# A change to a kernel

A Trainium2 kernel in Tile. Each change is traced through the code before it is run; then its result is given, and at the end why.

## The inputs

From the reference program:

~~~python
D_MODEL = 1024
BATCH = 1
SEQ = 256
DEPTH = 1
HEAD_DIM = 64
N_GROUPS = 4
GROUP_WIDTH = D_MODEL // N_GROUPS
H_FOX = GROUP_WIDTH // HEAD_DIM
H_DIFF = GROUP_WIDTH // HEAD_DIM
DIFF_QK_DIM = HEAD_DIM // 2
H_DSA = GROUP_WIDTH // HEAD_DIM
H_IDX = 4
D_IDX = 64
K_SEL_MAX = 256
CONV_CH = GROUP_WIDTH
CONV_WIDTH = 31
Q_BLOCK = 128
NUM_BUCKETS = 32
MAX_DISTANCE = 128
N_BIAS_HEADS = H_DIFF + H_DSA
N_EXPERTS = 32
TOP_K = 4
D_FF = D_MODEL
SWIGLU_LIMIT = 7.0
SWIGLU_ALPHA = 1.702
FORGET_BIAS_INIT = 4.0
DEEPNORM_ALPHA = (2 * DEPTH) ** 0.25
DEEPNORM_BETA = (8 * DEPTH) ** -0.25
LN_EPS = 1e-5
IN_WIDTHS = (GROUP_WIDTH, GROUP_WIDTH, GROUP_WIDTH, H_FOX,
             GROUP_WIDTH, GROUP_WIDTH, GROUP_WIDTH,
             GROUP_WIDTH, GROUP_WIDTH, GROUP_WIDTH, H_IDX * D_IDX, D_IDX, H_IDX,
             2 * CONV_CH)
N_IN = sum(IN_WIDTHS)
SPLIT_POINTS = tuple(sum(IN_WIDTHS[:i + 1]) for i in range(len(IN_WIDTHS) - 1))
V_SLOTS = (2, 6, 9)
F_SLOT = 3
~~~

The reference program's inputs, by name, type and shape:

~~~text
x: float32 [1, 256, 1024]
rel_bias: float32 [32, 8]
w_in: float32 [1, 1024, 3144]
forget_b: float32 [1, 4]
diff_lambda: float32 [1, 4, 32]
diff_norm_g: float32 [1, 64]
conv_w: float32 [1, 31, 256]
conv_b: float32 [1, 256]
conv_ln_g: float32 [1, 256]
conv_ln_b: float32 [1, 256]
w_out: float32 [1, 1024, 1024]
ln1_g: float32 [1, 1024]
ln1_b: float32 [1, 1024]
router_w: float32 [1, 1024, 32]
router_b: float32 [1, 32]
w_gu: float32 [1, 32, 1024, 2048]
b_gu: float32 [1, 32, 2048]
w_down: float32 [1, 32, 1024, 1024]
b_down: float32 [1, 32, 1024]
ln2_g: float32 [1, 1024]
ln2_b: float32 [1, 1024]
~~~

## The kernel

This version passes the check below. Parts that the changes do not touch are left out, as marked.

~~~python
import math
from contextlib import ExitStack
import numpy as np
import concourse.bass as bass
import concourse.tile as tile
from concourse import mybir
from concourse.bass import ds
import concourse._compat as _compat
def _warn_once_fixed(msg, *args, **kwargs):
    pass
_compat.warn_once_per_call_stack = _warn_once_fixed
_compat.log.warn_once_per_call_stack = _warn_once_fixed
try:
    bass.log.warn_once_per_call_stack = _warn_once_fixed
except Exception:
    pass
F32 = mybir.dt.float32
F32R = mybir.dt.float32r
I32 = mybir.dt.int32
AF = mybir.ActivationFunctionType
OP = mybir.AluOpType
AX = mybir.AxisListType
PSUM = bass.MemoryType.PSUM
PE, DVE, ACT, SP = (mybir.EngineType.PE, mybir.EngineType.DVE, mybir.EngineType.Activation,
                    mybir.EngineType.SP)
L, D, E, SLOTS = 256, 1024, 32, 32
ALPHA = 2 ** 0.25
EPS = 1e-5
LAMBDA_INIT = 0.8 - 0.6 * math.exp(0.0)
NEG = -1e30
BIG = 3e38
RING = 16
SLOT = 2048
KEEP = 6
CT = 16
WARM = 8
WARM3 = 8
WARM4 = 2
LARGE = 5
UPS = ((0, 2), (2, 4), (4, 8))
DOWNS = ((0, 1), (2, 3))
_W = (256, 256, 256, 4, 256, 256, 256, 256, 256, 256, 256, 64, 4, 512)
_N = ("fq", "fk", "fv", "ff", "dq", "dk", "dv", "sq", "sk", "sv", "iq", "ik", "iw", "cu")
_OFF = {n: (sum(_W[:i]), w) for i, (n, w) in enumerate(zip(_N, _W))}
CHUNKS = (("iq",), ("ik", "iw", "ff"), ("cu", 0), ("cu", 1), ("dq",), ("dk",), ("dv",), ("sq",), ("sk",), ("sv",),
          ("fq",), ("fk",), ("fv",))
def _cols(c):
    if len(c) == 2:
        o = _OFF[c[0]][0] + 256 * c[1]
        return [(o, 256)]
    return [_OFF[n] for n in c]
CW = [sum(w for _, w in _cols(c)) for c in CHUNKS]
NWI = len(CHUNKS)
_STAY = [("ident", 128), ("ones", 128), ("strict", 128), ("iota", 128), ("krow", 32), ("kcol", 2), ("sigma", 32),
         ("rep", 128), ("qmask", 4), ("half", 1), ("g1", 8), ("b1", 8)]
_FIRST = [("tri", 128), ("tri1", 128), ("causal", 256), ("hmask", 2), ("fb", 4), ("rb", 32), ("lam", 128), ("dng", 1),
          ("cw", 62), ("cb", 2), ("clg", 2), ("clb", 2), ("rw", 256)]
PK, PKW = {}, []
for _i, _l in enumerate((_STAY, _FIRST)):
    _o = 0
    for _n, _w in _l:
# ... lines 62 to 64 left out
SIGMA = [0, 13, 25, 17, 8, 19, 4, 18, 24, 6, 16, 7, 15, 3, 21, 11, 10, 1, 26, 22, 28, 5, 14, 20, 2, 23, 9, 27, 12, 29, 30, 31]
NPASS = [-(-min(L, 4 * L // max(1, _r)) // 32) for _r in SIGMA]
def _buckets():
    n = np.arange(L)
    nf = np.maximum(n, 1).astype(np.float32)
    large = 16 + (np.log(nf / np.float32(16)) / np.float32(math.log(128 / 16)) * np.float32(16)).astype(np.int32)
    return np.where(n < 16, n, np.minimum(large, 31))
def layout(x, rel_bias, w_in, forget_b, diff_lambda, diff_norm_g, conv_w, conv_b, conv_ln_g, conv_ln_b,
           w_out, ln1_g, ln1_b, router_w, router_b, w_gu, b_gu, w_down, b_down, ln2_g, ln2_b):
    f = np.float32
    A = {}
    A["xt"] = np.ascontiguousarray(x[0].T.reshape(8, 128, L).transpose(1, 0, 2))
    A["xs"] = np.ascontiguousarray(x[0].reshape(2, 128, D).transpose(1, 0, 2))
    for i, c in enumerate(CHUNKS):
        w = np.concatenate([w_in[0][:, o:o + n] for o, n in _cols(c)], axis=1)
        A[f"wi{i}"] = np.ascontiguousarray(w.reshape(8, 128, CW[i]).transpose(1, 0, 2)).reshape(128, 8 * CW[i])
# ... lines 81 to 91 left out
    P = {}
# ... lines 93 to 97 left out
    P["causal"] = np.where(k[None] <= i[:, None] + 128, 0.0, NEG).astype(f)
    P["ones"] = P["tri1"] = np.ones((128, 128), f)
    e = np.arange(E)
    key = np.where(e < 1, 1e5, -e)
# ... lines 102 to 108 left out
    P["fb"] = np.broadcast_to(forget_b, (128, 4))
    P["rb"] = np.broadcast_to(router_b, (128, 32))
    P["lam"] = np.broadcast_to(diff_lambda.reshape(1, 128), (128, 128))
    P["dng"] = np.tile(diff_norm_g[0], 2)[:, None]
    P["cw"] = conv_w[0].T.reshape(2, 128, 31).transpose(1, 0, 2).reshape(128, 62)
    for n, a in (("cb", conv_b), ("clg", conv_ln_g), ("clb", conv_ln_b)):
        P[n] = a[0].reshape(2, 128).T
    P["g1"] = ln1_g[0].reshape(8, 128).T
    P["b1"] = ln1_b[0].reshape(8, 128).T
    P["rw"] = router_w[0].reshape(8, 128, 32).transpose(1, 0, 2).reshape(128, 256)
    for n, l in (("pk0", _STAY), ("pk1", _FIRST)):
        A[n] = np.ascontiguousarray(np.concatenate([np.asarray(P[m], f) for m, _ in l], axis=1))
# ... lines 121 to 125 left out
def body(ctx, tc, nc, A, out, dbg=None):
    pk_p = ctx.enter_context(tc.tile_pool(name="pk", bufs=1))
    ring = ctx.enter_context(tc.tile_pool(name="ring", bufs=1))
    ps = ctx.enter_context(tc.tile_pool(name="ps", bufs=1, space=PSUM))
    ctx.enter_context(tc.manual_schedule())
    free_slots = list(range(RING))
    V, S, T, G = nc.vector, nc.scalar, nc.tensor, nc.gpsimd
    def dump(name, t):
        if dbg and name in dbg:
            nc.sync.dma_start(dbg[name], t)
    def bank(tag, shape, name=None):
        return ps.tile(shape, F32, name=name or tag, tag=tag)
    srcs = [(A[f"wi{i}"], 8 * CW[i]) for i in range(NWI)] + [(A["wo"][c], SLOT) for c in range(4)]
    srcs += [(A["we"][0, c], SLOT) for c in range(12)]
    tiles, fixed, where = [], {}, {}
    def slot(name="s", stay=False):
        i = free_slots.pop(0)
        t = fixed.get(i)
        if t is None:
            t = ring.tile([128, SLOT], F32, name=f"{name}{len(where)}", tag=f"w{i}")
            if stay:
                fixed[i] = t
        where[id(t)] = i, t
        return t
    def prefetch(keep, most=32):
        while len(free_slots) > keep and len(tiles) < min(len(srcs), most):
            src, w = srcs[len(tiles)]
            t = slot("w", len(tiles) >= NWI + 4)
            nc.sync.dma_start(t[:, :w], src)
            tiles.append(t)
    def free(*ts, keep=KEEP):
        free_slots.extend(where[id(t)][0] for t in ts)
        prefetch(keep)
    pk = [pk_p.tile([128, PKW[0]], F32, name="pk0")]
    def par(n, m=None):
        i, o, w = PK[n]
        return pk[i][:, o:o + (m or w)]
    ident = par("ident")
    bgs = [pk_p.tile([128, 512], F32, name=f"bg{i}") for i in range(2)]
    bd = pk_p.tile([128, 256], F32, name="bd")
    R1 = pk_p.tile([128, 2, 32], F32, name="R1")
    gates = pk_p.tile([128, 2, 32], F32, name="gates")
    fe = ExitStack()
    fp = fe.enter_context(tc.tile_pool(name="fe", bufs=1))
    fw = fe.enter_context(tc.tile_pool(name="few", bufs=2))
    xt = fp.tile([128, 8, L], F32, name="xt", tag="xt")
    xhl = [slot(), slot()]
    xh, xl = [t.rearrange("p (k n) -> p k n", k=8) for t in xhl]
    t5 = fp.tile([128, 8, L], F32, name="t5", tag="t5")
    tiles.append(slot("w"))
    for k in range(0, 8, 2):
        nc.sync.dma_start(xt[:, k:k + 2], A["xt"][:, k:k + 2])
        nc.sync.dma_start(tiles[0][:, k * 256:k * 256 + 512], A["wi0"][:, k * 256:k * 256 + 512])
    prefetch(KEEP, 3)
    pk.append(fp.tile([128, PKW[1]], F32, name="pk1"))
    for i in range(2):
        nc.sync.dma_start(pk[i], A[f"pk{i}"])
    prefetch(KEEP, 6)
    nc.sync.dma_start(t5, A["t5"])
    prefetch(KEEP)
    nc.scalar.dma_start(bd, A["bd"])
    def warm(tag, n, t=ident):
        p = bank(tag, [128, 128], "warm")
        for _ in range(n):
            T.matmul(p, t, t, start=True, stop=True)
    zero = fp.tile([128, 128], F32, name="zero", tag="sg")
    V.memset(zero, 0.0)
    warm("b7", WARM, zero)
    def rsqrt(t):
        G.tensor_tensor(t, t, par("half").to_broadcast(list(t.shape)), op=OP.pow)
    def R(t):
        return t.bitcast(F32R)
    def split(hi, lo, src):
        S.activation(R(hi), src, AF.Copy)
        V.tensor_tensor(R(lo), src, hi, op=OP.subtract)
    def mm3(o, l, r, first, last):
        for i, (x, y) in enumerate(((0, 0), (0, 1), (1, 0))):
            T.matmul(o, R(l[x]), R(r[y]), start=first and i == 0, stop=last and i == 2)
    for a in (0, 4):
        split(xh[:, a:a + 4], xl[:, a:a + 4], xt[:, a:a + 4])
    W, hi = {}, {}
    def view(t, c):
        return t[:, :8 * CW[c] if c < NWI else SLOT].rearrange("p (k n) -> p k n", k=8 if c < NWI else 2)
    def prep_hi(c):
        hi[c] = [slot("h")]
        S.activation(R(view(hi[c][0], c)), view(tiles[c], c), AF.Copy)
    def prep_lo(c, eng=V):
        hi[c].append(slot("l"))
        W[c] = [view(t, c) for t in hi[c]]
        eng.tensor_tensor(R(W[c][1]), view(tiles[c], c), W[c][0], op=OP.subtract)
        free(tiles[c], keep=KEEP)
    def prep(c, eng=V):
        prep_hi(c)
        prep_lo(c, eng)
    def done(c, keep=KEEP):
        free(*hi.get(c, [tiles[c]]), keep=keep)
    def projT(c, tag, rows=(128, 128)):
        p = bank(tag, [128, len(rows), L], "pj")
        for b, n in enumerate(rows):
            for k in range(8):
                o = slice(b * 128, b * 128 + n)
                if c in W:
                    mm3(p[:n, b], [w[:, k, o] for w in W[c]], (xh[:, k], xl[:, k]), k == 0, k == 7)
                else:
                    T.matmul(p[:n, b], view(tiles[c], c)[:, k, o], xt[:, k], start=k == 0, stop=k == 7)
        return p
    def projR(c, p, tbs=(0, 1)):
        for tb in tbs:
            s = slice(tb * 128, tb * 128 + 128)
            for k in range(8):
                mm3(p[:, tb], (xh[:, k, s], xl[:, k, s]), [w[:, k] for w in W[c]], k == 0, k == 7)
    def evac(name, p, scale=1.0, tag=None):
        t = fp.tile([128, 2, 256], F32, name=name, tag=tag or name)
        S.activation(t, p, AF.Copy, scale=scale)
        return t
    mx = fp.tile([128, 4, 2, 4], F32, name="mx")
    sm = fp.tile([128, 4, 2, 4], F32, name="sm")
    def soft(gi, qb, srcs_, biases):
        kl = 128 * (qb + 1)
        Pt = fw.tile([128, 4, L], F32, name="Pt", tag="Pt", bufs=3)
        m = mx[:, gi, qb]
        s = sm[:, gi, qb]
        for i in range(4):
            V.tensor_tensor_reduce(Pt[:, i, :kl], srcs_[i], biases[i], 1.0, -BIG, OP.add, OP.max, m[:, i:i + 1])
        V.tensor_scalar(m, m, -1.0, None, op0=OP.mult)
        for i in range(4):
            S.activation(Pt[:, i, :kl], Pt[:, i, :kl], AF.Exp, bias=m[:, i:i + 1], accum_out=s[:, i:i + 1])
        return Pt, s
    def soft64(gi, qb, pp, biasf):
        return soft(gi, qb, [pp(h) for h in range(4)], [biasf(h) for h in range(4)])
    def norm64(Ps, qb):
        kl = 128 * (qb + 1)
        Pt, s = Ps
        V.reciprocal(s, s)
        for h in range(4):
            V.tensor_scalar(Pt[:, h, :kl], Pt[:, h, :kl], s[:, h:h + 1], None, op0=OP.mult)
        return Pt
    def scores64(q, k, qb, tags, extra=None):
        kl = 128 * (qb + 1)
        p = [bank(t, [128, 2, kl], "sc") for t in tags]
        for h in range(4):
            r = slice(64 * (h % 2), 64 * (h % 2) + 64)
            T.matmul(p[h % 2][:, h // 2], q[r, h // 2, qb * 128:qb * 128 + 128], k[r, h // 2, :kl], start=True,
                     stop=extra is None)
            if extra is not None:
                extra(p[h % 2][:, h // 2], h, qb)
        return lambda h: p[h % 2][:, h // 2]
    def transp(P, qb, PT, tags):
        if qb == 0:
            p = bank(tags[0], [128, 4, 128], "tp")
            for h in range(4):
                T.transpose(p[:, h], P[:, h, :128], ident)
            S.activation(PT[:, :, 0], p, AF.Copy)
        else:
            for hp in range(2):
                p = bank(tags[hp], [128, 2, 2, 128], "tp")
                for a in range(2):
                    for kb in range(2):
                        T.transpose(p[:, a, kb], P[:, 2 * hp + a, kb * 128:kb * 128 + 128], ident)
                S.activation(PT[:, 2 * hp:2 * hp + 2, 1:3], p, AF.Copy)
    def pt_tile():
        t = slot()
        return t, t[:, :1536].rearrange("p (h b n) -> p h b n", h=4, b=3)
    def pv(PT, v, tag):
        py = bank(tag, [128, 2, L], "py")
        for h in range(4):
            r = slice(64 * (h % 2), 64 * (h % 2) + 64)
            T.matmul(py[r, h // 2], v[:, 0, 64 * h:64 * h + 64], PT[:, h, 0:2], start=True, stop=False)
            T.matmul(py[r, h // 2, 128:], v[:, 1, 64 * h:64 * h + 64], PT[:, h, 2], start=False, stop=True)
        return py
    w = view(tiles[0], 0)
    ps0 = [bank(f"b{b}", [128, L], "pj") for b in range(2)]
    for k in range(8):
        for b in range(2):
            T.matmul(ps0[b], w[:, k, b * 128:b * 128 + 128], xt[:, k], start=k == 0, stop=k == 7)
    done(0)
    prep(2)
    iq = fp.tile([128, 2, L], F32, name="iq", tag="q1")
    for b in range(2):
        S.activation(iq[:, b], ps0[b], AF.Copy)
    p = projT(1, "b7", (72,))
    done(1)
    ik = fp.tile([128, L], F32, name="ik")
    iwT = fp.tile([8, L], F32, name="iwT")
    S.activation(iwT, p[64:72, 0], AF.Copy)
    S.activation(ik[0:64], p[0:64, 0], AF.Copy)
    S.activation(ik[64:128], p[0:64, 0], AF.Copy)
    prep(3)
    pa = projT(2, "b6")
    done(2)
    p = bank("b0", [128, 2, 8], "iw")
    for tb in range(2):
        T.transpose(p[:, tb], iwT[:, tb * 128:tb * 128 + 128], ident[0:8, 0:8])
    p1 = [bank(f"b{2 + a}", [128, 2, L], "is") for a in range(2)]
    p0 = [bank(f"b{4 + a}", [128, 2, 128], "is") for a in range(2)]
    for qb in (1, 0):
        for h in range(4):
            r = slice(64 * (h % 2), 64 * (h % 2) + 64)
            T.matmul((p1 if qb else p0)[h % 2][:, h // 2], iq[r, h // 2, qb * 128:qb * 128 + 128],
                     ik[r, :128 * (qb + 1)], start=True, stop=True)
    prep(4, G)
    iw16 = fp.tile([128, 2, 4], F32, name="iw16")
    lf = fp.tile([128, 2, 4], F32, name="lf")
    V.tensor_scalar(iw16, p[:, :, 0:4], 1.0 / 16, None, op0=OP.mult)
    V.tensor_tensor(lf, p[:, :, 4:8], par("fb")[:, None, :].to_broadcast([128, 2, 4]), op=OP.add)
    rel = pk_p.tile([128, 2, 2, L], F32, name="rel", tag="z")
    rel0 = fp.tile([128, 2, 2, 128], F32, name="rel0", tag="q2")
    for a in range(2):
        S.activation(rel[:, a], p1[a], AF.Relu)
    for a in range(2):
        S.activation(rel0[:, a], p0[a], AF.Relu)
    isc = {}
    for qb, r in ((1, rel), (0, rel0)):
        kl = 128 * (qb + 1)
        sc = fp.tile([128, L], F32, name=f"isc{qb}")[:, :kl]
        mask = par("causal")[:, L - kl:]
        for h in range(4):
            V.scalar_tensor_tensor(sc, r[:, h % 2, h // 2], iw16[:, qb, h:h + 1], mask if h == 0 else sc,
                                   op0=OP.mult, op1=OP.add)
        isc[qb] = sc
    def topk(qb, r0, r1):
        sc = isc[qb]
        for r in range(r0, r1):
            m8 = fw.tile([128, 8], F32, name="m8", tag="m8")
            V.max(m8, sc)
            V.match_replace(sc, m8, sc, -BIG)
        if r1 == 8:
            V.tensor_scalar(sc, sc, -2e38, NEG, op0=OP.is_gt, op1=OP.mult)
    lt = fp.tile([128, 2, 32], F32, name="lt")
    lam4 = par("lam").rearrange("p (a b c) -> p a b c", a=2, b=2)
    V.tensor_tensor(lt, lam4[:, :, 0], lam4[:, :, 1], op=OP.mult)
    ls = fp.tile([128, 2], F32, name="ls")
    V.tensor_reduce(ls, lt, AX.X, OP.add)
    nlf = fp.tile([128, 2, 4], F32, name="nlf")
    V.tensor_scalar(nlf, lf, -1.0, None, op0=OP.mult)
    V.tensor_tensor(lf, lf, nlf, op=OP.min)
    S.activation(ls, ls, AF.Exp)
    S.activation(lf, lf, AF.Exp)
    S.activation(lf, lf, AF.Ln, bias=1.0)
    pg = projT(3, "b7")
    done(3)
    prep(5, G)
    cga = fp.tile([128, 2, 30 + L], F32, name="cga", tag="cga")
    G.memset(cga[:, :, :30], 0.0)
    sg = fp.tile([128, 2, L], F32, name="sg", tag="sg")
    S.activation(sg, pg, AF.Sigmoid)
    V.tensor_tensor(cga[:, :, 30:], pa, sg, op=OP.mult)
    cv = [fp.tile([128, 2, L], F32, name=f"cv{i}") for i in range(2)]
    cw = par("cw").rearrange("p (b j) -> p b j", b=2)
    prod = fp.tile([128, 2, L], F32, name="prod", tag="sg")
    def conv_pool(j0, j1):
        for j in range(j0, j1):
            o = prod if j else cv[0]
            G.tensor_tensor(o, cga[:, :, j:j + L], cw[:, :, j:j + 1].to_broadcast([128, 2, L]), op=OP.mult)
            if j:
                G.tensor_tensor(cv[0], cv[0], prod, op=OP.add)
    def conv_vec(j0, j1):
        for j in range(j0, j1):
            for b in range(2):
                x, w = cga[:, b, j:j + L], cw[:, b, j:j + 1]
                if j == CT:
                    V.tensor_scalar(cv[1][:, b], x, w, par("cb")[:, b:b + 1], op0=OP.mult, op1=OP.add)
                else:
                    V.scalar_tensor_tensor(cv[1][:, b], x, w, cv[1][:, b], op0=OP.mult, op1=OP.add)
    conv_pool(0, CT)
    prep(6)
    V.scalar_tensor_tensor(nlf, nlf, 0.0, lf, op0=OP.max, op1=OP.add)
    nlam = fp.tile([128, 1], F32, name="nlam")
    V.tensor_tensor(nlam, ls[:, 1:2], ls[:, 0:1], op=OP.subtract)
    V.tensor_scalar(nlam, nlam, -LAMBDA_INIT, None, op0=OP.add)
    dng = fp.tile([128, 1], F32, name="dng")
    V.tensor_scalar(dng, par("dng"), 1.0 - LAMBDA_INIT, None, op0=OP.mult)
    prep(7)
    p = projT(4, "b0")
    done(4)
    dq = evac("dq", p, 32 ** -0.5, "q2")
    prep(8)
    topk(1, 0, 4)
    p = projT(5, "b1")
    done(5)
    dk = evac("dk", p, tag="k2")
    def scores_diff(qb):
        kl = 128 * (qb + 1)
        p = [bank(f"b{2 + a}", [128, 2, kl], "ds") for a in range(4)]
        for hp in range(2):
            for a in range(4):
                r = slice(32 * a, 32 * a + 32)
                T.matmul(p[a][:, hp], dq[r, hp, qb * 128:qb * 128 + 128], dk[r, hp, :kl], start=True, stop=True)
        return p
    def soft_diff(ds_, qb, hp):
        kl = 128 * (qb + 1)
        return soft(1 + 2 * hp, qb, [ds_[a][:, hp] for a in range(4)],
                    [t5[:, 2 * hp + a // 2, L - kl:] for a in range(4)])
    Pdt = slot()
    Pd = [Pdt[:, 512 * qb:512 + 1024 * qb].rearrange("p (h n) -> p h n", h=4) for qb in range(2)]
    def norm_diff(Ps, qb, hp):
        kl = 128 * (qb + 1)
        Pt, s = Ps
        V.reciprocal(s, s)
        s2 = s.rearrange("p (h m) -> p h m", m=2)[:, :, 1]
        V.tensor_scalar(s2, s2, nlam, None, op0=OP.mult)
        for j in range(2):
            d = Pd[qb][:, 2 * hp + j]
            V.tensor_scalar(d, Pt[:, 2 * j, :kl], s[:, 2 * j:2 * j + 1], None, op0=OP.mult)
            V.scalar_tensor_tensor(d, Pt[:, 2 * j + 1, :kl], s[:, 2 * j + 1:2 * j + 2], d, op0=OP.mult, op1=OP.add)
    prep(9)
    ds_ = scores_diff(1)
    prep_hi(10)
    p = bank("b0", [128, 2, 256], "pr")
    projR(6, p)
    done(6)
    dv = evac("dv", p)
    d10 = soft_diff(ds_, 1, 0)
    d11 = soft_diff(ds_, 1, 1)
    topk(1, 4, 8)
    topk(0, 0, 8)
    dbias = [fp.tile([128, 4, 128], F32, name="dbias0"), t5[:, 4:8]]
    for qb in (0, 1):
        kl = 128 * (qb + 1)
        for h in range(4):
            G.tensor_tensor(dbias[qb][:, h], t5[:, 4 + h, L - kl:], isc[qb], op=OP.add)
    prep_lo(10)
    p = projT(7, "b1")
    done(7)
    sq = evac("sq", p, 0.125, "q1")
    norm_diff(d10, 1, 0)
    norm_diff(d11, 1, 1)
    prep_hi(11)
    p = projT(8, "b0")
    done(8)
    sk = evac("sk", p)
    ds_ = scores_diff(0)
    d00 = soft_diff(ds_, 0, 0)
    d01 = soft_diff(ds_, 0, 1)
    prep_lo(11)
    p = bank("b1", [128, 2, 256], "pr")
    projR(9, p)
    done(9)
    sv = evac("sv", p, tag="k2")
    prep_hi(12)
    norm_diff(d00, 0, 0)
    f1 = scores64(sq, sk, 1, ("b6", "b7"))
    norm_diff(d01, 0, 1)
    p = projT(10, "b0")
    done(10)
    fq = evac("fq", p, 0.125, "q2")
    f0 = scores64(sq, sk, 0, ("b2", "b3"))
    s1 = soft64(2, 1, f1, lambda h: dbias[1][:, h])
    prep_lo(12)
    s0 = soft64(2, 0, f0, lambda h: dbias[0][:, h])
    p = projT(11, "b1")
    done(11)
    fk = evac("fk", p)
    PTt, PT = pt_tile()
    transp(Pd[1], 1, PT, ("b4", "b5"))
    transp(Pd[0], 0, PT, ("b2",))
    P1 = norm64(s1, 1)
    P0 = norm64(s0, 0)
    prep_hi(13)
    prep_lo(13, G)
    conv_vec(CT, CT + 13)
    p = bank("b0", [128, 2, 256], "pr")
    projR(12, p, (0,))
    py = pv(PT, dv, "b5")
    free(Pdt, PTt)
    y2 = fp.tile([128, 2, L], F32, name="y2", tag="sg")
    S.activation(y2, py, AF.Square)
    projR(12, p, (1,))
    done(12)
    free(*xhl)
    pm = bank("b4", [128, 8], "ms")
    for i in range(4):
        T.matmul(pm[:, 2 * i:2 * i + 2], y2[:, i % 2, i // 2 * 128:i // 2 * 128 + 128], par("hmask"), start=True, stop=True)
    rms = fp.tile([128, 8], F32, name="rms")
    V.tensor_scalar(rms, pm, 1.0 / 64, EPS, op0=OP.mult, op1=OP.add)
    rsqrt(rms)
    fv = evac("fv", p, tag="dv")
    prep_hi(14)
    prep_lo(14, G)
    prep_hi(15)
    prep_lo(15, G)
    rwg = fp.tile([128, 2, 8, 32], F32, name="rwg")
    rw = par("rw").rearrange("p (k e) -> p k e", k=8)
    for i, n in enumerate(("g1", "b1")):
        G.tensor_tensor(rwg[:, i], rw, par(n)[:, :, None].to_broadcast([128, 8, 32]), op=OP.mult)
    rsum = fp.tile([128, 2, 32], F32, name="rsum")
    V.tensor_reduce(rsum, rwg.rearrange("p i k e -> p i e k"), AX.X, OP.add)
    p = bank("b6", [128, 2, 32], "pb")
    T.matmul(p, par("ones"), rsum, start=True, stop=True)
    rs = fp.tile([128, 2, 32], F32, name="rsx")
    V.tensor_copy(rs[:, 0], p[:, 0])
    V.tensor_tensor(rs[:, 1], p[:, 1], par("rb"), op=OP.add)
    tri = par("tri")
    triw = par("tri", L)
    def decay(o, h, qb):
        T.matmul(o, nlf[:, 0, h:h + 1].to_broadcast([128, 128]), triw[:, :128 * (qb + 1)], start=False, stop=qb == 0)
        if qb:
            T.matmul(o[:, 128:], nlf[:, 1, h:h + 1].to_broadcast([128, 128]), tri, start=False, stop=True)
    f1 = scores64(fq, fk, 1, ("b2", "b3"), decay)
    rx = fp.tile([128, 8, 64], F32, name="rx", tag="q1")
    S.activation(rx, rms[:, :, None].to_broadcast([128, 8, 64]), AF.Copy)
    PTt, PT = pt_tile()
    transp(P1, 1, PT, ("b6", "b7"))
    transp(P0, 0, PT, ("b1",))
    pm = bank("b0", [128, 2, L], "rs")
    for i in range(4):
        T.matmul(pm[:, i % 2, i // 2 * 128:i // 2 * 128 + 128], rx[:, 2 * i:2 * i + 2].rearrange("p a b -> p (a b)"), ident,
                 start=True, stop=True)
    f0 = scores64(fq, fk, 0, ("b4", "b6"), decay)
    pd = pv(PT, sv, "b7")
    free(PTt)
    S.activation(y2, pm, AF.Copy)
    s1 = soft64(0, 1, f1, lambda h: par("causal"))
    yhl = [slot(), slot()]
    yh, yl = [t.rearrange("p (k n) -> p k n", k=8) for t in yhl]
    V.scalar_tensor_tensor(y2, py, dng, y2, op0=OP.mult, op1=OP.mult)
    split(yh[:, 2:4], yl[:, 2:4], y2)
    s0 = soft64(0, 0, f0, lambda h: par("causal")[:, 128:])
    split(yh[:, 4:6], yl[:, 4:6], pd)
    xs = fp.tile([128, 2, D], F32, name="xs", tag="xt")
    nc.scalar.dma_start(xs, A["xs"])
    mix = [[bank(f"b{t}", [128, 512], "mix") for t in ts] for ts in ((0, 5), (1, 3))]
    def out_proj(c, k0, tbs=(0, 1)):
        w = W[NWI + c]
        for tb in tbs:
            for k in range(2):
                y = [t[:, k0 + k, tb * 128:tb * 128 + 128] for t in (yh, yl)]
                for n in range(2):
                    mm3(mix[tb][n], y, [t[:, k, n * 512:n * 512 + 512] for t in w], c == 0 and k == 0, c == 3 and k == 1)
        if 1 in tbs:
            done(NWI + c, 4)
    conv_vec(CT + 13, 31)
    V.tensor_tensor(cv[0], cv[0], cv[1], op=OP.add)
    F1 = norm64(s1, 1)
    F0 = norm64(s0, 0)
    prep_hi(16)
    out_proj(0, 2)
    rest = slot("res", True)
    res = rest.rearrange("p (j d) -> p j d", j=2)
    nc.sync.dma_start(rest, A["rows"][0:1].to_broadcast([128, SLOT]))
    cz = fp.tile([128, 2, 2, 128], F32, name="cz", tag="q2")
    pc = bank("b6", [128, 2, 2, 128], "pc")
    for tb in range(2):
        for b in range(2):
            T.transpose(pc[:, tb, b], cv[0][:, b, tb * 128:tb * 128 + 128], ident)
    st = fp.tile([128, 2, 6], F32, name="st", tag="st")
    mv = fp.tile([128, 2, 2], F32, name="mv", tag="mv")
    for tb in range(2):
        V.bn_stats(st[:, tb], pc[:, tb].rearrange("p a b -> p (a b)"))
    for tb in range(2):
        V.bn_aggr(mv[:, tb], st[:, tb])
    V.tensor_scalar(mv[:, :, 1:2], mv[:, :, 1:2], EPS, None, op0=OP.add)
    rsqrt(mv[:, :, 1])
    for tb in range(2):
        V.tensor_scalar(cz[:, tb], pc[:, tb], mv[:, tb, 0:1], mv[:, tb, 1:2], op0=OP.subtract, op1=OP.mult)
    prep_lo(16)
    PTt, PT = pt_tile()
    transp(F1, 1, PT, ("b2", "b7"))
    transp(F0, 0, PT, ("b2",))
    out_proj(1, 4, (0,))
    pz = bank("b6", [128, 2, 2, 128], "pz")
    for tb in range(2):
        for b in range(2):
            T.transpose(pz[:, b, tb], cz[:, tb, b], ident)
    cl = fp.tile([128, 2, L], F32, name="cl", tag="k2")
    cs = fp.tile([128, 2, L], F32, name="cs", tag="cga")
    for b in range(2):
        v = pz[:, b].rearrange("p a b -> p (a b)")
        g, c = par("clg")[:, b:b + 1], par("clb")[:, b:b + 1]
        S.activation(cs[:, b], v, AF.Sigmoid, bias=c, scale=g)
        V.tensor_scalar(cl[:, b], v, g, c, op0=OP.mult, op1=OP.add)
    V.tensor_tensor(cl, cl, cs, op=OP.mult)
    split(yh[:, 6:8], yl[:, 6:8], cl)
    bg = fp.tile([128, 512], F32, name="bg", tag="cga")
    nc.sync.dma_start(bg, A["bg"])
    out_proj(1, 4, (1,))
    py = pv(PT, fv, "b4")
    free(PTt)
    split(yh[:, 0:2], yl[:, 0:2], py)
    S.activation(rest, rest, AF.Copy, scale=ALPHA)
    split(*bgs, bg)
    out_proj(2, 6)
    out_proj(3, 0)
    free(*yhl, keep=0)
    def layernorm_stats(v):
        st = pk_p.tile([128, 2, 6], F32, name="lst", tag="lst")
        mv = pk_p.tile([128, 3], F32, name="lmv", tag="lmv", bufs=2)
        for n in range(2):
            V.bn_stats(st[:, n], v[:, n * 512:n * 512 + 512])
        V.bn_aggr(mv[:, 0:2], st)
        V.tensor_scalar(mv[:, 1:2], mv[:, 1:2], EPS, None, op0=OP.add)
        rsqrt(mv[:, 1:2])
        return mv
    z = pk_p.tile([128, 2, D], F32, name="z", tag="z")
    zT = fp.tile([128, 8, L], F32, name="zT", tag="t5")
    pl = [bank(t, [128, 32], "pl") for t in ("b4", "b6")]
    lg = pk_p.tile([128, 2, 36], F32, name="lg")
    lr = fp.tile([128, 2, 36], F32, name="lr")
    lb = fp.tile([128, 2, 32], F32, name="lb")
    m8 = pk_p.tile([128, 2, 8], F32, name="rm8")
    m4 = fp.tile([128, 2, 8], F32, name="rm4")
    sel = pk_p.tile([128, 2, 32], F32, name="sel")
    gs = pk_p.tile([128, 2], F32, name="gs")
    nm = pk_p.tile([128, 4], F32, name="nm")
    G.memset(lg[:, :, 32:], BIG)
    G.memset(m4[:, :, 4:], BIG)
    mvs = []
    def residual(tb):
        for n in range(2):
            o = z[:, tb, n * 512:n * 512 + 512]
            V.scalar_tensor_tensor(o, xs[:, tb, n * 512:n * 512 + 512], ALPHA, mix[tb][n], op0=OP.mult, op1=OP.add)
    def z_trans(tb):
        for g in range(2):
            p = bank(("b2", "b7")[g], [128, 4, 128], "zt")
            for a in range(4):
                k = 4 * g + a
                T.transpose(p[:, a], z[:, tb, k * 128:k * 128 + 128], ident)
            S.activation(zT[:, 4 * g:4 * g + 4, tb * 128:tb * 128 + 128], p, AF.Copy)
    def logits(tb):
        for k in range(8):
            T.matmul(pl[tb], zT[:, k, tb * 128:tb * 128 + 128], rwg[:, 0, k], start=k == 0, stop=k == 7)
    def normalize(tb):
        mv = mvs[tb]
        V.scalar_tensor_tensor(nm[:, tb:tb + 1], mv[:, 0:1], -1.0, mv[:, 1:2], op0=OP.mult, op1=OP.mult)
        V.scalar_tensor_tensor(lb[:, tb], rs[:, 0], nm[:, tb:tb + 1], rs[:, 1], op0=OP.mult, op1=OP.add)
        S.activation(z[:, tb], z[:, tb], AF.Identity, bias=nm[:, tb:tb + 1], scale=mv[:, 1:2])
    def choose(tb):
        V.scalar_tensor_tensor(lg[:, tb, :32], pl[tb], mvs[tb][:, 1:2], lb[:, tb], op0=OP.mult, op1=OP.add)
        V.max(m8[:, tb], lg[:, tb, :32])
        V.tensor_copy(m4[:, tb, :4], m8[:, tb, :4])
        V.match_replace(lr[:, tb], m4[:, tb], lg[:, tb], -BIG)
        V.tensor_scalar(sel[:, tb], lr[:, tb, :32], -2e38, None, op0=OP.is_lt)
    residual(0)
    z_trans(0)
    mvs.append(layernorm_stats(z[:, 0]))
    residual(1)
    z_trans(1)
    mvs.append(layernorm_stats(z[:, 1]))
    for tb in range(2):
        logits(tb)
    for tb in range(2):
        normalize(tb)
    warm("b0", WARM3)
    for tb in range(2):
        choose(tb)
    V.tensor_scalar(nm[:, 2:4], m8[:, :, 0], -1.0, None, op0=OP.mult)
    for tb in range(2):
        S.activation(gates[:, tb], lg[:, tb, :32], AF.Exp, bias=nm[:, 2 + tb:3 + tb])
    fe.close()
    mo = ctx.enter_context(tc.tile_pool(name="mo", bufs=1))
    mw = ctx.enter_context(tc.tile_pool(name="mw", bufs=2))
    iota = par("iota")
    acc = mo.tile([128, 2, D], F32, name="acc")
    fixed[RING] = mo.tile([128, SLOT], F32, name="wx")
    free_slots.append(RING)
    gT = mo.tile([128, L], F32, name="gT")
    hT8 = mo.tile([128, 8, 2, 128], F32, name="hT8")
    sel_q = mo.tile([128, 4, E], F32, name="sel_q")
    Rp = mo.tile([128, 2, E + 1], F32, name="Rp")
    gp = mo.tile([128, 2, E + 1], F32, name="gp")
    cnt = mo.tile([1, E], I32, name="cnt")
    cnt0 = mo.tile([1, 1], I32, name="cnt0")
    eid = mo.tile([1, E], I32, name="eid")
    kr = mo.tile([32, E], F32, name="kr")
    kc = mo.tile([32, 3], F32, name="kc")
    perm = mo.tile([32, E], F32, name="perm")
    for t in (Rp, gp):
        G.memset(t[:, :, E:], 0.0)
    R1T = hT8[0:32, 0].rearrange("p a b -> p (a b)")
    def order():
        pr_ = bank("b0", [32, E], "kr")
        pc_ = bank("b5", [32, 1], "kc")
        for tb in range(2):
            T.matmul(pr_, par("ones")[:, 0:32], sel[:, tb], start=tb == 0, stop=tb == 1)
        for tb in range(2):
            T.matmul(pc_, sel[:, tb], par("ones")[:, 0:1], start=tb == 0, stop=tb == 1)
        pr = [bank("b6", [128, 32], "pr0"), bank("b7", [128, 32], "pr1")]
        T.matmul(pr[0], par("strict"), sel[:, 0], start=True, stop=True)
        T.matmul(pr[1], par("ones"), sel[:, 0], start=True, stop=False)
        T.matmul(pr[1], par("strict"), sel[:, 1], start=False, stop=True)
        warm("b1", WARM4)
        V.tensor_copy(kc[:, 1:2], pc_)
        V.scalar_tensor_tensor(kr, pr_, 32.0, par("krow")[0:32], op0=OP.mult, op1=OP.add)
# ... lines 709 to 711 left out
        V.scalar_tensor_tensor(R1[:, 0], pr[0], 1.0, sel[:, 0], op0=OP.add, op1=OP.mult)
        V.tensor_reduce(kc[:, 2:3], perm, AX.X, OP.add)
        V.scalar_tensor_tensor(R1[:, 1], pr[1], 1.0, sel[:, 1], op0=OP.add, op1=OP.mult)
        V.tensor_scalar(perm, par("sigma")[0:32], kc[:, 2:3], None, op0=OP.is_equal)
        one_hot_x(0, 0)
        ps_ = [bank(tag, [1, E], "ord") for tag in ("b0", "b5")]
        for p, col in zip(ps_, (kc[:, 1:2], par("kcol")[0:32, 1:2])):
            T.matmul(p, col, perm, start=True, stop=True)
        for p, t in zip(ps_, (cnt, eid)):
            V.tensor_copy(t, p)
        po = {}
        def transposed(src, tT, tag):
            p = po[tag] = bank(tag, [128, L], "oT")
            for tb in range(2):
                T.transpose(p[0:32, tb * 128:tb * 128 + 128], src[:, tb], ident)
            S.activation(tT, p[0:32], AF.Copy)
        def permuted(tT, tag):
            p = po[tag][:, 0:2 * E].rearrange("p (t e) -> p t e", t=2)
            for tb in range(2):
                T.matmul(p[:, tb], tT[:, tb * 128:tb * 128 + 128], perm, start=True, stop=True)
            return p
        P = Px.rearrange("p t a b -> p t (a b)")
        pg = [bank(t, [128, 4, 128], "ga") for t in ("b6", "b7")]
        transposed(R1, R1T, "b2")
        gather_mm(P, pg[0], 0, 4)
        count(0)
        V.tensor_tensor(gates, gates, sel, op=OP.mult)
        V.tensor_reduce(gs, gates, AX.X, OP.add)
        V.reciprocal(gs, gs)
        V.tensor_tensor(gates, gates, gs[:, :, None].to_broadcast([128, 2, 32]), op=OP.mult)
        transposed(gates, gT[0:32], "b3")
        pq = bank("b1", [128, E], "sq")
        T.matmul(pq, par("rep")[0:32], perm, start=True, stop=True)
        pR = permuted(R1T, "b2")
        gather_ev(pg[0], XGx[0], 0, 4)
        gather_mm(P, pg[1], 4, 4)
        pG = permuted(gT[0:32], "b3")
        V.tensor_copy(Rp[:, :, :E], pR)
        V.tensor_tensor(sel_q, pq[:, None].to_broadcast([128, 4, E]),
                        par("qmask")[:, :, None].to_broadcast([128, 4, E]), op=OP.mult)
        gather_ev(pg[1], XGx[0], 4, 4)
        V.tensor_copy(gp[:, :, :E], pG)
    def gather_mm(P, p, k0, nk):
        for a in range(nk):
            k = k0 + a
            for tb in range(2):
                T.matmul(p[:, a], z[:, tb, k * 128:k * 128 + 128], P[:, tb], start=tb == 0, stop=tb == 1)
    def gather_ev(p, XG, k0, nk):
        for a in range(nk):
            k = k0 + a
            V.tensor_scalar(XG[:, k], p[:, a], par("g1")[:, k:k + 1], par("b1")[:, k:k + 1], op0=OP.mult, op1=OP.add)
    def gather(P, XG, k0, nk, tag):
        p = bank(tag, [128, nk, XG.shape[2]], "ga")
        gather_mm(P, p, k0, nk)
        gather_ev(p, XG, k0, nk)
    sels = {}
    def select(e):
        if e < E:
            sels[e] = mw.tile([128, 128], F32, name="sel_e", tag="sel_e")
            G.tensor_copy(R(sels[e]).rearrange("p (q s) -> p q s", q=4), sel_q[:, :, e:e + 1].to_broadcast([128, 4, SLOTS]))
    def bias(gu, e):
        for i, b in enumerate(bgs):
            T.matmul(gu, R(sels[e]), R(b), start=i == 0, stop=False, skip_group_check=True)
    def up(gu, wt, xg, ks):
        for k in ks:
            w = wt[k].rearrange("p (q n) -> p q n", q=4)
            for q in range(4):
                T.matmul(gu[32 * q:32 * q + 32], xg(k), w[:, q], start=False, stop=k == 7, skip_group_check=True)
    def act(gu, h):
        g, u = gu[:, 0:256], gu[:, 256:512]
        gc = mo.tile([128, 256], F32, name="gc", tag="gc")
        V.tensor_scalar(gc, g, 7.0, None, op0=OP.min)
        S.activation(h, gc, AF.Sigmoid, scale=1.702)
        V.tensor_scalar(u, u, 7.0, -7.0, op0=OP.min, op1=OP.max)
        V.scalar_tensor_tensor(gc, u, 1.0, gc, op0=OP.add, op1=OP.mult)
        V.tensor_tensor(h, h, gc, op=OP.mult)
    def h_trans(h, hT, gu):
        p = gu[:, 0:256].rearrange("p (a b) -> p a b", a=2)
        for j in range(2):
            T.transpose(p[:, j], h[:, j * 128:j * 128 + 128], ident)
        V.tensor_copy(hT, p)
    def down(wt, hT, rot, y, c):
        j = c // 2
        for q in (c % 2 * 2, c % 2 * 2 + 1):
            w = wt[8 + c].rearrange("p (c n) -> p c n", c=2)[:, q % 2]
            for n in range(4):
                o = 32 * ((n + rot) % 4)
                T.matmul(y[o:o + 32], hT[:, j, 32 * q:32 * q + 32], w[:, n * 256:n * 256 + 256],
                         start=(j == 0 and q == 0), stop=(j == 1 and q == 3), skip_group_check=True)
    NQ = E // 4
    XGs, PGs = {}, {}
    def start_quad(i):
        e0 = 4 * i + 1
        XGs[i] = mw.tile([128, 8, 4 * SLOTS], F32, name="XG", tag="XG")
        P = mo.tile([128, 2, 4, SLOTS], F32, name="P", tag="P")
        PG = mw.tile([128, 2, 2, 4, SLOTS], F32, name="PG", tag="PG")
        for tb in range(2):
            V.tensor_tensor(P[:, tb], iota[:, None, :SLOTS].to_broadcast([128, 4, SLOTS]),
                            Rp[:, tb, e0:e0 + 4, None].to_broadcast([128, 4, SLOTS]), op=OP.is_equal)
        for tb in range(2):
            for a in range(2):
                V.tensor_tensor(PG[:, tb, a], P[:, tb], gp[:, tb, e0:e0 + 4, None].to_broadcast([128, 4, SLOTS]),
                                op=OP.mult)
        PGs[i] = PG.rearrange("p t r a b -> p t (r a b)")
        return P.rearrange("p t a b -> p t (a b)")
    def pg_trans(PG, pgT, n0):
        p = bank("b6" if final else "b5", [128, 4, 128], "pgt")
        for a in range(2):
            s = 32 * ((4 - n0 - a) % 4)
            for tb in range(2):
                T.transpose(p[:, 2 * a + tb], PG[:, tb, s:s + 128], ident)
        S.activation(pgT[:, 2 * n0:2 * n0 + 4], p, AF.Copy)
    final = {}
    def carry(tb):
        for m in range(2):
            p = final[tb, m] = bank(("b2", "b5", "b3", "b4")[2 * tb + m], [128, 512], "final")
            T.matmul(p, ident, acc[:, tb, m * 512:m * 512 + 512], start=True, stop=False, skip_group_check=True)
    def scatter(pgT, ys, tb, m):
        f = final.get((tb, m))
        p = bank(f"b{1 + 2 * tb + m}", [128, 512], "sc") if f is None else f
        for n in range(2):
            T.matmul(p[:, n * 256:n * 256 + 256], pgT[:, 2 * (2 * m + n) + tb], ys[:, 2 * m + n],
                     start=f is None, stop=True, skip_group_check=True)
        if f is None:
            o = acc[:, tb, m * 512:m * 512 + 512]
            V.tensor_tensor(o, o, p, op=OP.add)
    def scatter_all(pgT, ys):
        for tb in range(2):
            for m in range(2):
                scatter(pgT, ys, tb, m)
    ys = mo.tile([128, 4, 256], F32, name="ys")
    G.memset(ys, 0.0)
    def b_down():
        p = bank("b3", [128, L], "gr")
        T.matmul(p, par("rep")[0:32], gT[0:32], start=True, stop=True)
        S.activation(gT, p, AF.Copy)
        for tb in range(2):
            for q in range(4):
                p = bank(f"b{1 + q}", [128, 256], "gb")
                g = slice(32 * q, 32 * q + 32)
                T.matmul(p, gT[g, tb * 128:tb * 128 + 128], bd[g], start=True, stop=True)
                a = acc[:, tb, q * 256:q * 256 + 256]
                V.tensor_tensor(a, a, p, op=OP.add)
    GU = tuple(f"b{p}" for p in range(8))
    XGx = [mo.tile([128, 8, 4 * SLOTS], F32, name=f"XGx{b}") for b in range(2)]
    hs = [mo.tile([128, 256], F32, name=f"h{p}") for p in range(2)]
    hTs = [hT8[:, p] for p in range(8)]
    Px = mo.tile([128, 2, 4, SLOTS], F32, name="Px")
    PGx = mo.tile([128, 2, 2, 4, SLOTS], F32, name="PGx")
# ... lines 861 to 865 left out
    def more(n, p):
        return tc.If(n > p * SLOTS, preferred_fallthrough_block=p == 0)
    def batch(e, p):
        return divmod(p - (e > 0), 4)
    def one_hot_x(e, p):
        rank = Rp[:, :, e] if e else R1[:, :, 0]
        for tb in range(2):
            V.tensor_scalar(Px[:, tb].rearrange("p a b -> p (a b)"), iota, float(p * SLOTS), rank[:, tb:tb + 1],
                            op0=OP.add, op1=OP.is_equal)
    def gather_batch(e, p):
        for k in (0, 4):
            gather(Px.rearrange("p t a b -> p t (a b)"), XGx[batch(e, p)[0]], k, 4, f"b{6 + k // 4}")
    def gather_x(e, n, np_, p):
        if p < np_:
            with more(n, p):
                one_hot_x(e, p)
                gather_batch(e, p)
                gather_x(e, n, np_, p + 4)
    def gather_early(e, n):
        if early(e + 1):
            m = count(e + 1)[1]
            with tc.If(n <= SLOTS):
                gather_x(e + 1, m, NPASS[e + 1], 1)
    def xg_of(e, p):
        if e and p == 0:
            i, j = divmod(e - 1, 4)
            return lambda k: XGs[i][:, k, SLOTS * j:SLOTS * j + SLOTS]
        i, j = batch(e, p)
        return lambda k: XGx[i][:, k, SLOTS * j:SLOTS * j + SLOTS]
    def large(e):
        return SIGMA[e] < LARGE
    def up_pass(e, wt, n, np_, gus, ks, p=0):
        if ks[0] == 0:
            bias(gus[p], e)
        up(gus[p], wt, xg_of(e, p), ks)
        if p + 1 < np_:
            with more(n, p + 1):
                up_pass(e, wt, n, np_, gus, ks, p + 1)
# ... lines 904 to 916 left out
    def rotation(e, p):
        return (e - 1) % 4 if e and p == 0 else batch(e, p)[1]
    def to_sbuf(e, y, p, dst):
        rot = rotation(e, p)
        for c in range(4):
            o = 32 * ((c + rot) % 4)
            V.tensor_copy(dst[o:o + 32, c], y[o:o + 32])
    def down_pass(e, wt, p):
        y = bank("b7" if e and p == 0 else GU[p], [128, 256], "y")
        for c in range(4):
            down(wt, hTs[p], rotation(e, p), y, c)
        to_sbuf(e, y, p, ys if e and p == 0 else ysx)
    DEFER = [e for e in range(E - 4) if large(e)]
    def one_hot_gates(e, p):
        one_hot_x(e, p)
        gate = gp[:, :, e] if e else gates[:, :, 0]
        for tb in range(2):
            V.tensor_scalar(PGx[:, tb], Px[:, tb, None].to_broadcast([128, 2, 4, SLOTS]), gate[:, tb:tb + 1], None,
                            op0=OP.mult)
    def down_batch(e, wt, n, np_, p):
        one_hot_gates(e, p)
        def passes(q):
            down_pass(e, wt, q)
            if q + 1 < min(np_, p + 4):
                with more(n, q + 1):
                    passes(q + 1)
        passes(p)
        scatter_batch()
        if p + 4 < np_:
            with more(n, p + 4):
                down_batch(e, wt, n, np_, p + 4)
    def scatter_batch():
        for n0 in (0, 2):
            pg_trans(PGx.rearrange("p t r a b -> p t (r a b)"), pgTx, n0)
        scatter_all(pgTx, ysx)
    def down_all(e, wt, n, np_, gus):
        def one():
            h_trans(hs[0], hTs[0], gus[0])
            down_pass(e, wt, 0)
        if np_ > 1:
            with more(n, 1) as c:
                down_pass(e, wt, 0)
                down_batch(e, wt, n, np_, 1)
            with c.Else():
                one()
        else:
            one()
    def down_part(e, wt, n, np_, yb, cs, p=0):
        for c in cs:
            down(wt, hTs[p], rotation(e, p), yb[p][:, 0:256], c)
        if p + 1 < np_:
            with more(n, p + 1):
                down_part(e, wt, n, np_, yb, cs, p + 1)
    def early(e):
        return e > 1 and SIGMA[e] < LARGE
    def evacuate(e, n, np_, yb, p=0):
        to_sbuf(e, yb[p][:, 0:256], p, ys if e and p == 0 else ybs[batch(e, p)[0]])
        if p + 1 < np_:
            with more(n, p + 1):
                evacuate(e, n, np_, yb, p + 1)
    def scatter_large(e, n, np_, p):
        one_hot_gates(e, p)
        for n0 in (0, 2):
            pg_trans(PGx.rearrange("p t r a b -> p t (r a b)"), pgTl, n0)
        scatter_all(pgTl, ybs[batch(e, p)[0]])
        if p + 4 < np_:
            with more(n, p + 4):
                scatter_large(e, n, np_, p + 4)
    loads = {0: (None, None, tiles[NWI + 4:])}
    def load(e, part):
        if e == 0 or e >= E:
            return
        if part == 0:
            loads[e] = (nc.values_load(cnt[:, e:e + 1], engines=(SP,)),
                        nc.values_load(eid[:, e:e + 1], engines=(SP,), min_val=0, max_val=E - 1), [])
        n, x, wt = loads[e]
        wt += [slot("w", True) for _ in range(4)]
        with more(n, 0):
            for c in range(4 * part, 4 * part + 4):
                nc.sync.dma_start(wt[c], A["we"][ds(x, 1), c].rearrange("o p n -> p (o n)"))
    counts = {}
    def count(e):
        if e not in counts:
            c = cnt[:, e:e + 1] if e else cnt0
            sets = [(PE,), (PE, DVE, ACT)] + [(DVE,)] * large(e) + [(PE, DVE, ACT, SP)] * (e == E - 2)
            counts[e] = [nc.values_load(c, engines=engines) for engines in sets]
        return counts[e]
    sels[0] = mw.tile([128, 128], F32, name="sel_e", tag="sel_e")
    G.tensor_tensor(R(sels[0]).rearrange("p (q s) -> p q s", q=4), par("qmask")[:, :, None].to_broadcast([128, 4, SLOTS]),
                    par("rep")[:, 0:1, None].to_broadcast([128, 4, SLOTS]), op=OP.mult)
    order()
    Pn = start_quad(0)
# ... lines 1009 to 1013 left out
    for e in range(E - 2):
# ... lines 1015 to 1026 left out
        if e == E - 3:
            g2 = mw.tile([128, D], F32, name="g2", tag="XG")
            b2 = hT8[:, 4:8].rearrange("p s j t -> p (s j t)")
            for t, c in ((g2, 0), (b2, D)):
                nc.sync.dma_start(t, A["rows"][1:2, c:c + D].to_broadcast([128, D]))
        if e and j == 0:
            if i + 1 < NQ:
                Pn = start_quad(i + 1)
            pgT = mo.tile([128, 8, 128], F32, name="pgT", tag="pgT")
# ... lines 1036 to 1058 left out
        elif i + 1 < NQ:
            gather(Pn, XGs[i + 1], 2 * j, 2, "b6")
        count(e + 1)
        if e - 1 in DEFER:
# ... lines 1063 to 1115 left out
    def finish(tb):
        mv = mvs[tb]
        f0, f1 = final[tb, 0], final[tb, 1]
        c1 = slice(512 + cut, D)
        S.activation(o[:, tb, c1], f1[:, cut:], AF.Identity, bias=mv[:, 2:3], scale=mv[:, 1:2])
        G.tensor_tensor(o[:, tb, c1], o[:, tb, c1], g2[:, c1], op=OP.mult)
        G.tensor_tensor(o[:, tb, c1], o[:, tb, c1], b2[:, c1], op=OP.add)
        for f, c in ((f0, slice(0, 512)), (f1[:, :cut], slice(512, 512 + cut))):
            V.scalar_tensor_tensor(o[:, tb, c], f, mv[:, 0:1], g2[:, c], op0=OP.subtract, op1=OP.mult)
        c0 = slice(0, 512 + cut)
        V.scalar_tensor_tensor(o[:, tb, c0], o[:, tb, c0], mv[:, 1:2], b2[:, c0], op0=OP.mult, op1=OP.add)
    for tb in range(2):
        st = pk_p.tile([128, 2, 6], F32, name="lst", tag="lst")
        mv = pk_p.tile([128, 3], F32, name="lmv", tag="lmv", bufs=2)
# ... lines 1130 to 1143 left out
_OUTS = [((1, L, D), "float32")]
def kernel(**inputs):
# ... lines 1146 to 1150 left out
    A = {}
    feed = {}
    for n, a in arrays.items():
        feed[f"in_{n}_dram"] = a
        A[n] = nc.dram_tensor(f"in_{n}_dram", a.shape, mybir.dt.from_np(a.dtype), kind="ExternalInput").ap()
    out = nc.dram_tensor("out_0_dram", _OUTS[0][0], F32, kind="ExternalOutput").ap()
# ... lines 1157 to 1162 left out
~~~

## The check

Each version is built for the chip and then run in the instruction-level simulator with its race detector on. The run must end, and the outputs must be finite and agree with the reference within bounds. A version can fail by a data race, a semaphore race, a deadlock, NaN or inf, wrong values, a read of memory that it has not written, or a refusal by the build. The simulator fills memory that was never written with NaN and refuses most reads of bytes that still belong to an earlier tile. Tile gives a tile its slot at its first write; tiles of one tag take their slots in the order in which the code first writes them, while other ready work may be reordered; a deadlock over slots is found when the kernel is built.

## Change 1, to the kernel above

~~~diff
--- before.py
+++ after.py
@@ -323,11 +323,22 @@
             r = slice(64 * (h % 2), 64 * (h % 2) + 64)
             T.matmul((p1 if qb else p0)[h % 2][:, h // 2], iq[r, h // 2, qb * 128:qb * 128 + 128],
                      ik[r, :128 * (qb + 1)], start=True, stop=True)
+    rwg = fp.tile([128, 2, 8, 32], F32, name="rwg")
+    rw = par("rw").rearrange("p (k e) -> p k e", k=8)
+    for i, n in enumerate(("g1", "b1")):
+        G.tensor_tensor(rwg[:, i], rw, par(n)[:, :, None].to_broadcast([128, 8, 32]), op=OP.mult)
     prep(4, G)
     iw16 = fp.tile([128, 2, 4], F32, name="iw16")
     lf = fp.tile([128, 2, 4], F32, name="lf")
     V.tensor_scalar(iw16, p[:, :, 0:4], 1.0 / 16, None, op0=OP.mult)
     V.tensor_tensor(lf, p[:, :, 4:8], par("fb")[:, None, :].to_broadcast([128, 2, 4]), op=OP.add)
+    rsum = fp.tile([128, 2, 32], F32, name="rsum")
+    V.tensor_reduce(rsum, rwg.rearrange("p i k e -> p i e k"), AX.X, OP.add)
+    pb = bank("b6", [128, 2, 32], "pb")
+    T.matmul(pb, par("ones"), rsum, start=True, stop=True)
+    rs = fp.tile([128, 2, 32], F32, name="rsx")
+    V.tensor_copy(rs[:, 0], pb[:, 0])
+    V.tensor_tensor(rs[:, 1], pb[:, 1], par("rb"), op=OP.add)
     rel = pk_p.tile([128, 2, 2, L], F32, name="rel", tag="z")
     rel0 = fp.tile([128, 2, 2, 128], F32, name="rel0", tag="q2")
     for a in range(2):
@@ -504,17 +515,6 @@
     prep_lo(14, G)
     prep_hi(15)
     prep_lo(15, G)
-    rwg = fp.tile([128, 2, 8, 32], F32, name="rwg")
-    rw = par("rw").rearrange("p (k e) -> p k e", k=8)
-    for i, n in enumerate(("g1", "b1")):
-        G.tensor_tensor(rwg[:, i], rw, par(n)[:, :, None].to_broadcast([128, 8, 32]), op=OP.mult)
-    rsum = fp.tile([128, 2, 32], F32, name="rsum")
-    V.tensor_reduce(rsum, rwg.rearrange("p i k e -> p i e k"), AX.X, OP.add)
-    p = bank("b6", [128, 2, 32], "pb")
-    T.matmul(p, par("ones"), rsum, start=True, stop=True)
-    rs = fp.tile([128, 2, 32], F32, name="rsx")
-    V.tensor_copy(rs[:, 0], p[:, 0])
-    V.tensor_tensor(rs[:, 1], p[:, 1], par("rb"), op=OP.add)
     tri = par("tri")
     triw = par("tri", L)
     def decay(o, h, qb):
~~~

### Trace

1. The hunks in order.
 - Hunk 1a, after the indexer score matmuls: allocates `rwg` (fp, [128,2,8,32]) and issues two GpSimd multiplies of `par("rw")` by `g1` and `b1`, ahead of `prep(4, G)`.
 - Hunk 1b, after `lf`: `rsum` and its VectorE reduce; `pb = bank("b6", [128, 2, 32], "pb")`; one matmul with `par("ones")`; `rs` with two VectorE reads of `pb`.
 - Hunk 2 removes the same block after `prep_lo(15, G)`, where the PSUM tile was named `p`.

2. Operands of 1a. `rw` lies in `_FIRST`, so `par("rw")` is in `pk[1]`; `g1` and `b1` lie in `_STAY`, in `pk[0]`. Both tiles are appended and loaded by `nc.sync.dma_start(pk[i], A[f"pk{i}"])` before any of this. GpSimd touches only SBUF here. Output [128,8,32] matches `rw` viewed as k=8, e=32, and the broadcast `[128, 8, 32]`. This closes.

3. Names. Does the new block disturb `p`, the "iw" tile in b0 that `iw16` and `lf` read? The PSUM tile is now `pb`, and those two reads come before it. `rs` and `rwg` are next used in `normalize` and `logits`, with no printed rebinding between. In the old place, `fv = evac("fv", p, tag="dv")` precedes the removed block, and `p` is not read at that level before its next assignment. This closes.

4. Space. `rwg`, `rsum` and `rsx` had their own default tags in the `bufs=1` pool `fp` before, and still have them with the same shapes. The pool does not grow.

5. Engine rules of 1b. The matmul output is 64 fp32 columns, 256 bytes, inside one 2 KiB bank, with both operands fp32 in SBUF. `rs[:, 1]` takes `pb[:, 1]` from PSUM and `par("rb")` from SBUF. The Trainium skill (PSUM page) allows at most one PSUM tensor input to a VectorE instruction; there is one. This closes.

6. Who holds b6 at the new place? `ps` has `bufs=1`, so tag `b6` has one slot. Shortly before stands `pa = projT(2, "b6")`, shape [128,2,256] fp32, 2048 bytes, the whole bank. `done(2)` frees ring slots only and does not release `pa`. The question is whether `pa` has been read for the last time before `pb` is written.
 The only printed read of `pa` is `V.tensor_tensor(cga[:, :, 30:], pa, sg, op=OP.mult)`. It stands after `pg = projT(3, "b7")`, `prep(5, G)` and the Sigmoid, all well below the new block. So `pa` is live across `pb`'s first write.

7. What orders the two tiles. `pb` needs the slot of `pa`, whose release depends on every accessor, including the `cga` multiply. The body runs under `tc.manual_schedule()`, so each engine keeps the written order.
 - PE: `projT(2)`, the iw transposes, 8 score matmuls, then `T.matmul(pb, ...)`, which waits for `pa`'s release; `projT(3, "b7")` is behind it.
 - VectorE: `iw16`, `lf`, `rsum`, then `V.tensor_copy(rs[:, 0], pb[:, 0])`, which waits for the `pb` matmul; the `cga` multiply is behind it.
 Cycle one: the `pb` matmul waits for the `cga` multiply, the multiply sits behind the `rs` copy on VectorE, and the copy waits for the matmul.
 Cycle two: the multiply needs `sg`, `sg` needs `pg`, and `projT(3)` is behind the `pb` matmul on PE. Neither cycle has an exit.

8. Could this instead be a silent overwrite of `pa`, giving wrong values or a stale read? That would need `pb` to take the slot while `pa` still has an accessor. The slot is granted at first write after release, and release waits for all accessors, so the write is blocked rather than let through. Tag order does not help, since `pa` is already written and holds the slot.

9. The removed place. There `f1 = scores64(sq, sk, 1, ("b6", "b7"))` had held b6, and its reads by `soft64(2, 1, ...)` came before the old block. The later `transp(P1, 1, PT, ("b6", "b7"))` and `scores64(fq, fk, 0, ("b4", "b6"), decay)` now follow `f1` directly, after its reads. No wait needed elsewhere goes with the block.

10. The remaining new dependency, GpSimd multiplies before `prep(4, G)`, delays `prep_lo(4)` only by two instructions that depend on the parameter DMAs. No cycle arises there.

11. Weighing. Operands, names, space and engine rules hold. The one fault is b6 reused while `pa` waits for its gate multiply. It is met on every schedule, because two in-order queues both close the cycle, and a slot deadlock is found when the kernel is built. The forecast is a deadlock over the single b6 slot, before any value is computed.

Verdict before the run: it deadlocks (chance of passing: 3 in 100).

### Result

The version deadlocked.

~~~text
DeadlockException: Deadlock detected!
Tile pb_251 (needed by I-252, InstMatmult from kernel.py::338) is waiting for a slot of tag 'b6' of pool 'ps' (bufs=1); all of that tag's slots are held by pj_172.
If the tiles on a line above must be live at the same time, raise bufs= for their tag or give some of them another tag.
  line 1157, in kernel: with _tile.TileContext(nc) as tc:
~~~

## Trying a fix

Steps 6 and 7 found this: I-252 at line 338 is the `pb` matmul, and `pj_172`, holding the one `b6` slot, is `pa`. The repair needs a bank already drained. `b1` serves: its `ps0[1]` is read into `iq` earlier, and `projT(5, "b1")` comes later.

~~~diff
--- before.py
+++ after.py
@@ -335,5 +335,5 @@
     rsum = fp.tile([128, 2, 32], F32, name="rsum")
     V.tensor_reduce(rsum, rwg.rearrange("p i k e -> p i e k"), AX.X, OP.add)
-    pb = bank("b6", [128, 2, 32], "pb")
+    pb = bank("b1", [128, 2, 32], "pb")
     T.matmul(pb, par("ones"), rsum, start=True, stop=True)
     rs = fp.tile([128, 2, 32], F32, name="rsx")
~~~

The score matmuls ahead of `pb` already need `iq`, so `ps0[1]` is drained before `pb` asks for `b1`. Both `rs` reads precede `projT(5, "b1")`. The new risk is PE waiting on `rsum`, which needs the GpSimd products and the parameter loads; VectorE work ahead of `rsum` needs only earlier PE and ScalarE work, so no cycle appears. Shapes and space stay unchanged, and a pass is very likely. Chance of passing: 95 in 100.

The patched version passed the check.

The run confirms that `b1` is free at this place and that the early products, reduce, matmul and `rs` reads all pass; the patched version was not run on a chip. The patch cures the fault and gives up nothing of the change. The forecast's "needs only earlier PE and ScalarE work" is false: `lf` also reads `par("fb")`, which a DMA loads. That wait closes no cycle.

## Why change 1 failed

The deciding rule: a tag with one slot gives it at a tile's first write, and the next tile waits until the holder is released, which needs the holder's last read; under `tc.manual_schedule()` each engine keeps the written order, so the wait never ends if that read stands behind an instruction that waits for the slot, directly or through another instruction. Before the change the block stood after `prep_lo(15, G)`, below both the `cga` multiply and the `soft64(2, 1, ...)` reads of the next `b6` tile, so its wait always had an end.

On a chip. The build stops while the instructions are being ordered, so no program exists and nothing reaches a chip.

The trace in hindsight. The forecast was right. Steps 6 and 7 decided it and hold. The patched version keeps the early GpSimd multiplies and the reduce, which settles steps 2 and 10 in their favour.

Step 9 is half false in "`transp(P1, 1, PT, ("b6", "b7"))` and `scores64(fq, fk, 0, ("b4", "b6"), decay)` now follow `f1` directly": in the order of tag `b6`, the `transp` tile does follow the tile of the `sq`/`sk` scores, but the `scores64(fq, fk, 0, ...)` tile follows `transp`'s. Step 2 is loose in saying that both parameter tiles are appended: `pk0` is the first element of the list `pk`, and only `pk1` is appended. The verdict rests on neither.

To carry over. When a block that takes a PSUM tag with one slot is moved earlier under a manual schedule, find the last read of the tile then holding that tag, and check whether that read, or anything that it needs, stands on any engine's queue behind a moved instruction that waits for the slot, directly or through another instruction.
